# Slot bookkeeping for the weight ring: recording each slot's last user and gating look-ahead reservation on it

A Trainium2 kernel in Tile, reviewed for correctness before it was run.

## The reference

~~~python
import jax
import jax.numpy as jnp
from jax import lax
import numpy as np
D_MODEL = 2048
BATCH = 1
SEQ = 256
DEPTH = 2
LRU_WIDTH = D_MODEL // 2
LRU_HEADS = 4
LRU_BLOCK = LRU_WIDTH // LRU_HEADS
CONV_WIDTH = 4
LRU_C = 8.0
HGRN_WIDTH = D_MODEL // 2
HGRN_EXPAND = 128
HGRN_HEADS = HGRN_WIDTH // HGRN_EXPAND
HGRN_HEAD_V = HGRN_WIDTH // HGRN_HEADS
HGRN_CHUNK = 64
ATTN_HEADS = 16
HEAD_DIM = D_MODEL // ATTN_HEADS
ROPE_DIM = HEAD_DIM // 4
ROPE_THETA = 500000.0
DILATED_GROUPS = ((128, 1), (512, 4), (2048, 16))
DSWA_BLOCK = 128
D_FF = 4 * D_MODEL
NORM_EPS = 1e-6
N_EVEN = (DEPTH + 1) // 2
N_ODD = DEPTH // 2
IN_SPLITS = (LRU_WIDTH, 2 * LRU_WIDTH, 2 * LRU_WIDTH + HGRN_WIDTH,
             2 * LRU_WIDTH + 2 * HGRN_WIDTH, 2 * LRU_WIDTH + 3 * HGRN_WIDTH)
IN_COLS = 2 * LRU_WIDTH + 4 * HGRN_WIDTH
kernel_name = 'hybrid_rglru_hgrn2_dilated_swa'
F32 = jnp.float32
def rms_norm(x, gain):
    xf = x.astype(F32)
    y = xf * lax.rsqrt(jnp.mean(xf * xf, axis=-1, keepdims=True) + NORM_EPS)
    return (y * gain.astype(F32)).astype(x.dtype)
def causal_depthwise_conv(x, w, b):
    out = lax.conv_general_dilated(
        x, w[:, None, :].astype(x.dtype), window_strides=(1,),
        padding=[(CONV_WIDTH - 1, 0)], dimension_numbers=('NWC', 'WIO', 'NWC'),
        feature_group_count=x.shape[-1])
    return out + b.astype(x.dtype)
def rg_lru(xb, w_a, b_a, w_i, b_i, lam):
    bsz, seq, _ = xb.shape
    xf = xb.astype(F32)
    xh = xf.reshape(bsz, seq, LRU_HEADS, LRU_BLOCK)
    r = jax.nn.sigmoid(jnp.einsum('bshi,hij->bshj', xh, w_a.astype(F32)).reshape(bsz, seq, LRU_WIDTH)
                       + b_a.astype(F32))
    i = jax.nn.sigmoid(jnp.einsum('bshi,hij->bshj', xh, w_i.astype(F32)).reshape(bsz, seq, LRU_WIDTH)
                       + b_i.astype(F32))
    log_a = -LRU_C * r * jax.nn.softplus(-lam.astype(F32))
    a = jnp.exp(log_a)
    u = jnp.sqrt(-jnp.expm1(2.0 * log_a)) * (i * xf)
    def combine(left, right):
        a_l, h_l = left
        a_r, h_r = right
        return a_l * a_r, a_r * h_l + h_r
    _, h = lax.associative_scan(combine, (a, u), axis=1)
    return h
def hgrn2(q_raw, f_raw, v_raw, g_raw, lower_bound, g_norm):
    bsz, seq, _ = q_raw.shape
    n_chunks = seq // HGRN_CHUNK
    q = jax.nn.silu(q_raw.astype(F32))
    fz = f_raw.astype(F32)
    log_f = jnp.log(lower_bound + (1.0 - lower_bound) * jax.nn.sigmoid(fz))
    k = (1.0 - lower_bound) * jax.nn.sigmoid(-fz)
    def to_chunks(t, d):
        return t.reshape(bsz, n_chunks, HGRN_CHUNK, HGRN_HEADS, d).transpose(1, 0, 3, 2, 4)
    xs = (to_chunks(q, HGRN_EXPAND), to_chunks(k, HGRN_EXPAND),
          to_chunks(log_f, HGRN_EXPAND), to_chunks(v_raw.astype(F32), HGRN_HEAD_V))
    causal = jnp.tril(jnp.ones((HGRN_CHUNK, HGRN_CHUNK), dtype=bool))[None, None, :, :, None]
    def chunk_step(state, inp):
        qc, kc, gc, vc = inp
        b = jnp.cumsum(gc, axis=2)
        b_last = b[:, :, -1:, :]
        o_inter = jnp.einsum('bhtk,bhkv->bhtv', qc * jnp.exp(b), state)
        decay = jnp.exp(jnp.where(causal, b[:, :, :, None, :] - b[:, :, None, :, :], -jnp.inf))
        scores = jnp.einsum('bhtk,bhsk,bhtsk->bhts', qc, kc, decay)
        o_intra = jnp.einsum('bhts,bhsv->bhtv', scores, vc)
        new_state = (jnp.exp(b_last[:, :, 0, :])[..., None] * state
                     + jnp.einsum('bhsk,bhsv->bhkv', kc * jnp.exp(b_last - b), vc))
        return new_state, o_inter + o_intra
    state0 = jnp.zeros((bsz, HGRN_HEADS, HGRN_EXPAND, HGRN_HEAD_V), F32)
    _, o = lax.scan(chunk_step, state0, xs)
    o = o.transpose(1, 0, 3, 2, 4).reshape(bsz, seq, HGRN_HEADS, HGRN_HEAD_V)
    o = o * lax.rsqrt(jnp.mean(o * o, axis=-1, keepdims=True) + NORM_EPS)
    o = o.reshape(bsz, seq, HGRN_WIDTH) * g_norm.astype(F32)
    return o * jax.nn.silu(g_raw.astype(F32))
def recurrent_mixers(h, w_in, conv_w, conv_b, w_a, b_a, w_i, b_i, lam, lower_bound, g_norm, w_out):
    proj = h @ w_in
    x_lru, y_lru, q_h, f_h, v_h, g_h = jnp.split(proj, list(IN_SPLITS), axis=-1)
    lru = rg_lru(causal_depthwise_conv(x_lru, conv_w, conv_b), w_a, b_a, w_i, b_i, lam)
    lru = lru * jax.nn.gelu(y_lru.astype(F32), approximate=True)
    hg = hgrn2(q_h, f_h, v_h, g_h, lower_bound, g_norm)
    mixed = jnp.concatenate([lru, hg], axis=-1).astype(h.dtype)
    return mixed @ w_out
def partial_rope(t, positions):
    half = ROPE_DIM // 2
    inv_freq = 1.0 / (ROPE_THETA ** (jnp.arange(half, dtype=F32) * (2.0 / ROPE_DIM)))
    ang = positions.astype(F32)[:, :, None, None] * inv_freq
    cos, sin = jnp.cos(ang), jnp.sin(ang)
    t1 = t[..., :half]
    t2 = t[..., half:ROPE_DIM]
    return jnp.concatenate([t1 * cos - t2 * sin, t2 * cos + t1 * sin, t[..., ROPE_DIM:]], axis=-1)
def dilated_branch(q, k, v, window, dilation):
    bsz, seq, nh, hd = q.shape
    n_dist = window // dilation
    qb = DSWA_BLOCK
    length = seq // dilation
    nb = -(-length // qb)
    lp = nb * qb
    groups = bsz * dilation
    def to_sub(t):
        t = t.reshape(bsz, length, dilation, nh, hd).transpose(0, 2, 3, 1, 4).reshape(groups, nh, length, hd)
        t = jnp.pad(t, ((0, 0), (0, 0), (0, lp - length), (0, 0)))
        return t.reshape(groups, nh, nb, qb, hd)
    def band(t):
        prev = jnp.pad(t, ((0, 0), (0, 0), (1, 0), (0, 0), (0, 0)))[:, :, :-1]
        return jnp.concatenate([prev, t], axis=3)
    def from_sub(t):
        t = t.reshape(groups, nh, lp, -1)[:, :, :length]
        return t.reshape(bsz, dilation, nh, length, -1).transpose(0, 3, 1, 2, 4).reshape(bsz, seq, nh, -1)
    qs = to_sub(q)
    kb = band(to_sub(k))
    vb = band(to_sub(v))
    s = jnp.einsum('ghnqd,ghnkd->ghnqk', qs, kb)
    qi = jnp.arange(qb)[:, None]
    kj = jnp.arange(2 * qb)[None, :]
    dist = qi - kj + qb
    key_idx = jnp.arange(nb)[:, None, None] * qb - qb + kj[None]
    mask = (dist >= 0) & (dist <= n_dist) & (key_idx >= 0)
    s = jnp.where(mask, s, -jnp.inf)
    m = jnp.max(s, axis=-1)
    p = jnp.exp(s - m[..., None])
    l = jnp.sum(p, axis=-1)
    o = jnp.einsum('ghnqk,ghnkd->ghnqd', p, vb)
    return from_sub(m), from_sub(l), from_sub(o)
def dilated_attention(h, positions, w_qkv, w_o):
    bsz, seq, _ = h.shape
    qkv = (h @ w_qkv).astype(F32).reshape(bsz, seq, 3, ATTN_HEADS, HEAD_DIM)
    q = partial_rope(qkv[:, :, 0], positions) * (HEAD_DIM ** -0.5)
    k = partial_rope(qkv[:, :, 1], positions)
    v = qkv[:, :, 2]
    branches = [dilated_branch(q, k, v, w, d) for (w, d) in DILATED_GROUPS]
    m_max = branches[0][0]
    for br in branches[1:]:
        m_max = jnp.maximum(m_max, br[0])
    w0 = jnp.exp(branches[0][0] - m_max)
    num = w0 * branches[0][2]
    den = w0 * branches[0][1]
    for m_b, l_b, o_b in branches[1:]:
        w_b = jnp.exp(m_b - m_max)
        num = num + w_b * o_b
        den = den + w_b * l_b
    out = (num / den).reshape(bsz, seq, D_MODEL).astype(h.dtype)
    return out @ w_o
def squared_relu_mlp(h, w1, w2):
    return jnp.square(jax.nn.relu(h @ w1)) @ w2
def setup_inputs(seed: int = 0) -> dict:
    key = jax.random.key(seed)
    ks = jax.random.split(key, 20)
    def nrm(k, shape, scale):
        return jax.random.normal(k, shape, F32) * scale
    x = nrm(ks[0], (BATCH, SEQ, D_MODEL), 1.0)
    positions = jnp.broadcast_to(jnp.arange(SEQ, dtype=jnp.int32), (BATCH, SEQ))
    norm_mix = 1.0 + nrm(ks[1], (DEPTH, D_MODEL), 0.05)
    norm_mlp = 1.0 + nrm(ks[2], (DEPTH, D_MODEL), 0.05)
    final_norm = 1.0 + nrm(ks[3], (D_MODEL,), 0.05)
    rec_w_in = nrm(ks[4], (N_EVEN, D_MODEL, IN_COLS), D_MODEL ** -0.5)
    rec_conv_w = nrm(ks[5], (N_EVEN, CONV_WIDTH, LRU_WIDTH), CONV_WIDTH ** -0.5)
    rec_conv_b = nrm(ks[6], (N_EVEN, LRU_WIDTH), 0.01)
    lru_w_a = nrm(ks[7], (N_EVEN, LRU_HEADS, LRU_BLOCK, LRU_BLOCK), LRU_BLOCK ** -0.5)
    lru_b_a = nrm(ks[8], (N_EVEN, LRU_WIDTH), 0.01)
    lru_w_i = nrm(ks[9], (N_EVEN, LRU_HEADS, LRU_BLOCK, LRU_BLOCK), LRU_BLOCK ** -0.5)
    lru_b_i = nrm(ks[10], (N_EVEN, LRU_WIDTH), 0.01)
    a_pow_c = jax.random.uniform(ks[11], (N_EVEN, LRU_WIDTH), F32, minval=0.9, maxval=0.999)
    a_base = a_pow_c ** (1.0 / LRU_C)
    lru_lambda = jnp.log(a_base) - jnp.log1p(-a_base)
    hgrn_lb_logits = nrm(ks[12], (DEPTH + 1, HGRN_WIDTH), 0.5)
    hgrn_g_norm = 1.0 + nrm(ks[13], (N_EVEN, HGRN_WIDTH), 0.05)
    rec_w_out = nrm(ks[14], (N_EVEN, D_MODEL, D_MODEL), D_MODEL ** -0.5)
    attn_w_qkv = nrm(ks[15], (N_ODD, D_MODEL, 3 * D_MODEL), D_MODEL ** -0.5)
    attn_w_o = nrm(ks[16], (N_ODD, D_MODEL, D_MODEL), D_MODEL ** -0.5)
    mlp_w1 = nrm(ks[17], (DEPTH, D_MODEL, D_FF), D_MODEL ** -0.5)
    mlp_w2 = nrm(ks[18], (DEPTH, D_FF, D_MODEL), D_FF ** -0.5)
    return {'x': x, 'positions': positions, 'norm_mix': norm_mix, 'norm_mlp': norm_mlp,
            'final_norm': final_norm, 'rec_w_in': rec_w_in, 'rec_conv_w': rec_conv_w,
            'rec_conv_b': rec_conv_b, 'lru_w_a': lru_w_a, 'lru_b_a': lru_b_a,
            'lru_w_i': lru_w_i, 'lru_b_i': lru_b_i, 'lru_lambda': lru_lambda,
            'hgrn_lb_logits': hgrn_lb_logits, 'hgrn_g_norm': hgrn_g_norm,
            'rec_w_out': rec_w_out, 'attn_w_qkv': attn_w_qkv, 'attn_w_o': attn_w_o,
            'mlp_w1': mlp_w1, 'mlp_w2': mlp_w2}
def reference(x, positions, norm_mix, norm_mlp, final_norm, rec_w_in, rec_conv_w, rec_conv_b,
              lru_w_a, lru_b_a, lru_w_i, lru_b_i, lru_lambda, hgrn_lb_logits, hgrn_g_norm,
              rec_w_out, attn_w_qkv, attn_w_o, mlp_w1, mlp_w2):
    lower_bounds = jnp.cumsum(jax.nn.softmax(hgrn_lb_logits.astype(F32), axis=0), axis=0)
    h = x
    for layer in range(DEPTH):
        hn = rms_norm(h, norm_mix[layer])
        j = layer // 2
        if layer % 2 == 0:
            mix = recurrent_mixers(hn, rec_w_in[j], rec_conv_w[j], rec_conv_b[j], lru_w_a[j],
                                   lru_b_a[j], lru_w_i[j], lru_b_i[j], lru_lambda[j],
                                   lower_bounds[layer], hgrn_g_norm[j], rec_w_out[j])
        else:
            mix = dilated_attention(hn, positions, attn_w_qkv[j], attn_w_o[j])
        h = h + mix
        h = h + squared_relu_mlp(rms_norm(h, norm_mlp[layer]), mlp_w1[layer], mlp_w2[layer])
    return rms_norm(h, final_norm)
_drawn_inputs = setup_inputs
def setup_inputs(seed=0):
    import zlib
    import numpy as np
    out = dict(_drawn_inputs(seed))
    spreads = {}
    factors = {'rec_conv_b': 3.025, 'lru_b_a': 64.0, 'lru_b_i': 58.083, 'hgrn_lb_logits': 3.279}
    for name, (base, spread) in spreads.items():
        noise = np.random.default_rng([zlib.crc32(name.encode()), seed]).standard_normal(out[name].shape)
        drawn = base * np.exp(spread * noise) if base else spread * noise
        out[name] = jnp.asarray(drawn.astype(out[name].dtype))
    for name, factor in factors.items():
        out[name] = (out[name] * factor).astype(out[name].dtype)
    return out
~~~

## The kernel before

This version read memory that it had not written, or went out of bounds:

~~~text
RuntimeError: Attempt to read data for sbuf tensor low0_56 (id: 8) accessed memory that's potentially conflicting with
  - raw0_55 (line 40, id: 7)
~~~

Parts that the change does not touch are left out, as marked.

~~~python
import math
from contextlib import ExitStack
import numpy as np
import concourse.bass as bass
import concourse.tile as tile
from concourse import mybir
from concourse._compat import with_exitstack
F32 = mybir.dt.float32
F32R = mybir.dt.float32r
BF16 = mybir.dt.bfloat16
I32 = mybir.dt.int32
I8 = mybir.dt.int8
AF = mybir.ActivationFunctionType
OP = mybir.AluOpType
AX = mybir.AxisListType
PSUM = bass.MemoryType.PSUM
P = 128
S = 256
D = 2048
KB = D // P
EPS = 1e-6
LEVELS = (1, 2, 4, 8, 16, 32, 64)
NLEV = len(LEVELS)
COLS = {}
# ... lines 25 to 30 left out
NCOL = _at
TC_ID, TC_LNC, TC_FREQ = 0, 128, 512
NTAB = 528
@with_exitstack
def trunk_kernel(ctx, tc, head, x, xtok, xback, cols, tab, masks, pos, fin, w_in, w_gate, w_out, w_qkv, w_o, w1, w2, out):
    nc = tc.nc
    pool = lambda name, bufs=1, **kw: ctx.enter_context(tc.tile_pool(name=name, bufs=bufs, **kw))
    nc.alloc_sbuf_tensor("arena", [P, RING * 2048], F32, side="right")
    base = nc.sbuf_top
    place = lambda name, dtype, n: nc.alloc_sbuf_tensor_at(f"{name}{n}", [P, 2048], dtype, offset=base + n * 8192)[:, :]
    ring = [(place("raw", F32, n), place("low", F32R, n)) for n in range(RING)]
    cst = pool("cst")
    act = pool("act")
    whi = pool("whi", 3)
    tmp = pool("tmp", 2)
# ... lines 46 to 63 left out
    V, A, T = InOrder(nc.vector), InOrder(nc.scalar), nc.tensor
    xall = act.tile([P, KB * S], F32, name="xall")
    xres = xall.rearrange("p (j d) -> p j d", j=2)
    bufa = act.tile([P, KB, 2 * S], F32R, name="bufa")
    class Chunks:
        def __init__(self):
            self.tiles = [act.tile([P, 4, 2 * S], F32R, name=f"bufb{n}") for n in range(4)]
# ... lines 71 to 80 left out
    opening = openers.enter_context(tc.tile_pool(name="opening", bufs=1))
    head_in = opening.tile([P, 8 * (S + 512) + P], F32, name="both_in")
# ... lines 83 to 85 left out
    x_in = opening.tile([P, 8, S], F32, name="x_in")
    units = []
    made = {}
    loads, casts = [], []
    def plan(src, n):
        units.extend((src, i) for i in range(n))
    wider = lambda src, i: src is w1 and i % 16 == 8 and i != 8
    order_of = lambda src, i: ORDERS[3 if wider(src, i) else 0 if src is w1 and i not in (0, 64) or src is w_o and not i
                                     else 2 if src is w2 and i == 120 else 1]
    def plan2(src, i):
        for what, u in order_of(src, i):
            units.append((src, None if u is None else i + u, what, i))
    for g, step in enumerate(ORDER.split()):
        if step[0] == "G":
            units.append((w_gate, int(step[1])))
        else:
            units.extend((w_in, 4 * PLACE[step] + i) for i in range(4))
    units.extend((w_out, 4 * n + g) for n in range(2) for g in (2, 3, 0, 1))
    plan2(w_out, 8)
    for layer in range(2):
        if layer:
            for i in range(0, 48, 8):
                plan2(w_qkv, i)
            plan2(w_o, 0)
            plan2(w_o, 8)
        for q in range(4):
            for src in (w1, w2):
                for n in range(0, 4, 2):
                    plan2(src, layer * 64 + q * 16 + 4 * n)
    at = [0, 0, 4]
    def slot():
        ring.append(ring.pop(0))
        return ring[-1]
    seeds = []
    class Weights:
        def __init__(self, raw, step=2048, lo=None):
            self.raw = raw and raw[0]
            self.hi = whi.tile([P, 2048], F32R, name="hi")
            self.lo = (lo or raw)[1]
            for at in range(0, 2048, step) if step else ():
                self.split(at, step)
        def split(self, at, n, w=None):
            h, l = self.part(at, n)
            if w is None:
                w = self.raw[:, at:at + n]
            elif len(w.shape) > 2:
                h, l = (t.rearrange("p (k c) -> p k c", c=512) for t in (h, l))
            casts[:] = [after(A.copy(h, w), seeds + casts)]
# ... lines 134 to 140 left out
        def part(self, at, n):
            return self.hi[:, at:at + n], self.lo[:, at:at + n]
    def fetch():
        u = at[0]
        if u >= len(units):
            return
        at[0] += 1
        src, i = units[u][:2]
        while at[2] <= u:
            reserve()
        with stream():
            held.update(have.pop(u))
            if len(units[u]) > 2:
                combine(u, *units[u])
                return
            made[u] = Weights(held["w"], 2048 if src is w_in else 1024)
    held, have, queue = {}, {}, []
    def reserve():
        u = at[2]
        if u >= len(units):
            return
        at[2] += 1
        got = have[u] = {}
        src, i, what, i0 = (units[u] + (None, None))[:4]
        def load(name, j, home=None):
            got[name] = slot() if home is None else (home.tile([P, 2048], F32, name="bufb2" if home is act else name),)
            queue[:] = [after(nc.sync.dma_start(got[name][0], src[j]), queue)]
            return queue
        with stream():
            if what is None:
                loads[:] = load("w", i)
            elif what == "t1":
                load("t1", i, both)
                load("a", i0)
            elif what in ("n", "d", "e2"):
                load(what, i)
            elif what == "e1":
                load("e1", i, act)
            if what is not None and what[0] in "te" and what != "e3":
                got["lo"] = slot()
            if u + 1 < len(units) and units[u + 1][2:3] == ("t2",):
                load("c", i0 + 5)
    turned_h = []
    first_sum = []
    def combine(u, src, i, what, i0):
        def add(to, x, y):
            return V.tensor_tensor(held[to][0], held[x][0], held[y][0], OP.add)
        if what == "t1":
            held["s"] = (both.tile([P, 2048], F32, name="s"),)
            i = add("s", "a", "t1")
            first_sum[:] = [after(i, [])]
            if src is w_qkv and i0 == 8:
                after(i, [made[u - 1].ins.name])
        def make(step=2048):
            if what[0] == "e":
                make_more(u, src, what, i0)
                return
            made[u] = Weights(held[{"t1": "s", "t2": "s", "t3": "t1", "t4": "s"}.get(what, what)], step,
                              held["lo"] if what[0] == "t" else None)
        if what == "n" and src is w2 and i0 % 16 == 0 and i == i0 + 6:
            make()
            for name in turned_h:
                tc.add_manual_dep(made[u].ins, name, NOSYNC, reason="order on one engine")
            return
        ahead = units[u + 1][2:3] if u + 1 < len(units) else ()
        if ahead == ("t2",):
            nc.gpsimd.dma_start(held["t1"][0], src[i0 + 5], accum_op=OP.add)
            if (src is w2 and (i0 == LATE_SUM or i0 % 16 == 0)) or (src is w1 and i0 == 64):
                make()
                after(add("s", "s", "c"), [made[u].ins.name])
                return
            add("s", "s", "c")
        make()
        if what == "c":
            nc.gpsimd.dma_start(held["s"][0], src[i0 + 1], accum_op=OP.add)
    def make_more(u, src, what, i0):
        made[u] = Weights(None, 0, held["e2" if what == "e3" else "lo"])
        more, = held["e1"]
        sums_, other = more[:, :1024], more[:, 1024:]
        if what == "e1":
            made[u].split(0, 1024, sums_)
            V.tensor_tensor(sums_, sums_, other, OP.add)
            made[u].split(1024, 1024, sums_)
            nc.gpsimd.dma_start(other, src[i0 + 6][:, 1024:], accum_op=OP.add)
        elif what == "e2":
            raw = held["e2"][0]
            V.tensor_tensor(sums_, sums_, raw[:, 1024:], OP.add)
            made[u].split(1024, 1024, raw[:, 1024:])
            made[u].split(0, 1024, sums_)
            nc.gpsimd.dma_start(sums_, src[i0 + 6][:, :1024], accum_op=OP.add)
        elif what == "e3":
            made[u].split(0, 1024, other)
            made[u].split(1024, 1024, held["e2"][0][:, :1024])
        else:
            made[u].split(0, 1024, sums_)
    def fetch_first():
        for u in range(4):
            at[0] += 1
            if u < 2:
                made[u] = Weights(None, 0, slot())
                m = u + 1
                for k in range(4 * u, 4 * u + 4, m):
                    piece = slice(at_head(k), at_head(k + m) if k else S + 512 + KB)
                    nc.sync.dma_start(head_in[:, piece], head[:, piece])
                    for i in range(k, k + m):
                        args = (bufa[:, i], block_in(i)[:, :S], gains0[:, i:i + 1])
                        if i:
                            split_to(*args)
                        else:
                            V.tensor_scalar(bufa[:, 0, :S], block_in(0)[:, :S], gains0[:, :1], None, op0=OP.mult)
                        made[u].split((i - 4 * u) * 512, 512, block_in(i)[:, None, S:])
                        if not i:
                            low_to(*args)
                continue
            src, i = units[u]
            made[u] = Weights(slot(), 0)
            r = made[u].raw
            nc.sync.dma_start(x_in[:, 4 * u - 8:4 * u - 4], x[:, 4 * u - 8:4 * u - 4])
            n = 1024 if u == 2 else 2048
            for m in range(0, 2048, n):
                nc.sync.dma_start(r[:, m:m + n], src[i][:, m:m + n])
            step = 1 if u == 2 else 2
            for m in range(0, 4, step):
                for k in range(4 * u + m, 4 * u + m + step):
                    args = (bufa[:, k], x_in[:, k - 8], gains0[:, k:k + 1])
                    after(high_to(*args), casts if u == 3 else ())
                    low_to(*args)
                made[u].split(512 * m, 512 * step)
    ticks, lanes, lows = [], {}, []
    def settle():
        with stream():
            while lows:
                lows.pop(0)()
    def unit(src, i):
        settle()
        u = at[1]
        assert units[u][0] is src and units[u][1] in (None, i), (u, i)
        at[1] += 1
        if u + 2 >= at[0]:
            fetch()
        while src is not w_in and at[2] < len(units) and at[2] <= u + (3 if units[at[2]][0] is w_out else 5):
            reserve()
        return made.pop(u)
    chain = []
    def mm(*args, **kw):
        chain[:] = [after(T.matmul(*args, **kw), chain)]
    def turn(out_, in_):
        chain[:] = [after(T.transpose(out_, in_, ident), chain)]
    later, turns, steps = [], [], []
    def flush(due=None):
        todo = later[:due]
        del later[:due]
        for f in todo:
# ... lines 294 to 300 left out
    def after(ins, names):
        ins = getattr(ins, "ins", ins)
        for n in names:
            tc.add_manual_dep(ins, n, NOSYNC, reason="order on one engine")
# ... lines 305 to 307 left out
    spare = cst.tile([P, 1], F32, name="spare")
    def lut(out_, in_, func, **kw):
        i = A.activation(out_, in_, func, **kw)
        if luts["kind"] != tables[func]:
            luts.update(kind=tables[func], before=luts["now"], now=[])
        luts["now"].append(after(i, luts["now"][:1] or luts["before"]))
        return i
    def direct(p, w, jobs):
# ... lines 316 to 332 left out
    c_ = cst.tile([P, NCOL + 34], F32, name="c_")[:, :NCOL]
    col = lambda n, i=0, w=1: c_[:, COLS[n][0] + i:COLS[n][0] + i + w]
    ones = tmp.tile([P, ONES], F32, name="nr", bufs=1)[:, :P]
    V.memset(ones, 1.0)
    lut(spare, ones[:, :1], AF.Exp)
    warm = psc.tile([P, P], F32, name="po", bufs=1)
    for _ in range(WARM):
        T.matmul(warm, ones, ones, start=True, stop=True)
    with tc.high_priority():
        fetch_first()
        nc.sync.dma_start(c_, cols)
    opened = [made[3].ins.name]
    tab_ = cst.tile([P, NTAB], F32, name="tab_")
    msk = cst.tile([P, NLEV + 2, P], I8, name="msk")
    ident = tab_[:, TC_ID:TC_ID + P]
    lnc = tab_[:, TC_LNC:TC_LNC + 384]
    epsc = cst.tile([P, 1], F32, name="epsc")
    V.memset(epsc, EPS)
    class Norm:
        def __init__(self, next=True):
            self.next = next
            self.ss = tmp.tile([P, 2, 4], F32, name="ss", bufs=2)
        def add(self, j, n, at=0, m=512, to=None):
            q = tmp.tile([P, S], F32, name="z").bitcast(BF16)
            A.activation(q[:, :m], xres[:, j, n * 512 + at:n * 512 + at + m], AF.Square,
                         accum_out=self.ss[:, j, n:n + 1] if to is None else to)
        def mean(self):
            m = tmp.tile([P, 2], F32, name="nm2", bufs=2)
# ... lines 361 to 367 left out
    def rstd(nrm):
        r = tmp.tile([P, 2], F32, name="nr2", bufs=2)
        rsqrt(r, nrm.mean(), 2)
        return r
    def rsqrt(r, v, n):
        t = tmp.tile([P, n], F32, name=f"rs{n}", bufs=2)
# ... lines 374 to 379 left out
    def tokens(src, i0, mov, kgs=(0, 1, 2, 3), by_k=False, behind=(), then=()):
        ps = [pmm.tile([P, 512], F32, name="p") for _ in range(2)]
        for g in kgs:
            w = unit(src, i0 + g)
            opens, ends = g == kgs[0], g == kgs[-1]
            hi, lo = ([t[:, i * 512:i * 512 + 512] for i in range(4)] for t in (w.hi, w.lo))
            xs = lambda i, j, at=0: mov[:, 4 * g + i, at + j * P:at + j * P + P]
            if by_k:
                for i in range(4):
                    if ends and i == 1:
                        chain.extend(behind)
                    if src is w_in and not ends:
                        parts = [(j, *p) for p in ((0, hi[i]), (S, hi[i]), (0, lo[i])) for j in range(2)]
                    else:
                        parts = [(j, *p) for j in range(2) for p in ((0, hi[i]), (0, lo[i]), (S, hi[i]))]
                        if opens and not i:
                            parts.insert(1, parts.pop(3))
                    for n, (j, at_, w_) in enumerate(parts):
                        mm(ps[j], xs(i, j, at_), w_, start=opens and not i and at_ == 0 and w_ is hi[0],
                           stop=ends and i == 3 and not any(p[0] == j for p in parts[n + 1:]))
                    if i % 2 and ticks:
                        tick(ticks.pop(0))
            else:
                for j in range(2):
                    if ends and not j:
                        chain.extend(behind)
                    parts = [(i, *p) for i in range(4) for p in ((0, hi[i]), (S, hi[i]))]
                    parts += [(i, 0, lo[i]) for i in range(4)]
                    for n, (i, at_, w_) in enumerate(parts):
                        mm(ps[j], xs(i, j, at_), w_, start=opens and not n, stop=ends and n == 11)
                    if ticks:
                        tick(ticks.pop(0))
            turn_some(1)
            for f in steps.pop(0) if steps else ():
                f()
            for m in then[kgs.index(g)] if then else ():
                mixed_forms(m)
        return ps
    def tick(which):
        for name in which.strip("."):
            if name not in "ab":
                settle()
            with urgent():
                while lanes[name] and next(lanes[name][0], True):
                    lanes[name].pop(0)
        settle()
    def tokens_group(step, rt=None, by_k=False, behind=()):
        ticks[:] = TICKS.get(step, "").split()
        ps = tokens(w_in, 4 * PLACE[step], bufa, by_k=by_k)
        v = vgs.tile([P, 2, 512], F32, name="tk", bufs=7)
        with urgent():
# ... lines 431 to 434 left out
    vgs = mixers.enter_context(tc.tile_pool(name="vgs", bufs=1))
    wk = mixers.enter_context(tc.tile_pool(name="wk", bufs=2))
    fetch()
    halfs = [after(nc.sync.dma_start(xres[:, 0], xtok[:, 0]), loads)]
    m = tmp.tile([P, 2], F32, name="nm2", bufs=2)
    squares = act.tile([P, 8, S], F32, name="bufb3")
# ... lines 441 to 444 left out
    vfirst = tokens_group("v0", by_k=True, behind=halfs[1:])
    load = after(nc.sync.dma_start(xres[:, 1], xback), loads)
    for d, f in ((tab_, tab), (msk[:, :NLEV], masks)):
        load = after(nc.sync.dma_start(d, f), [load])
    square(1)
    V.tensor_scalar(m, m, 1.0 / D, EPS, op0=OP.mult, op1=OP.add)
    rt = tmp.tile([P, 2], F32, name="nr2", bufs=2)
# ... lines 452 to 454 left out
    sp = cst.tile([P, 8], F32, name="sp")
    lam = col("lam", 0, 8)
    e1 = cst.tile([P, 8], F32, name="e1")
    e2 = cst.tile([P, 8], F32, name="e2")
    e3 = cst.tile([P, 8], F32, name="e3")
    after(V.scalar_tensor_tensor(e1, lam, -1.0, lam, op0=OP.mult, op1=OP.min), opened)
    lut(e1, e1, AF.Exp)
    V.tensor_scalar(e2, e1, 2.0, None, op0=OP.add)
    V.reciprocal(e2, e2)
    V.tensor_tensor(e1, e1, e2, OP.mult)
    V.tensor_tensor(e2, e1, e1, OP.mult)
    V.memset(e3, 1.0 / 17)
    for d in (15, 13, 11, 9, 7, 5, 3, 1):
        V.tensor_tensor(e3, e3, e2, OP.mult)
        V.tensor_scalar(e3, e3, 1.0 / d, None, op0=OP.add)
    V.tensor_tensor(e3, e3, e1, OP.mult)
    after(V.tensor_scalar(sp, lam, -1.0, 0.0, op0=OP.mult, op1=OP.max), opened)
    V.scalar_tensor_tensor(sp, e3, 2.0, sp, op0=OP.mult, op1=OP.add)
    sp8 = cst.tile([P, 8], F32, name="sp8")
    V.tensor_scalar(sp8, sp, -8.0, None, op0=OP.mult)
    sp4 = cst.tile([P, 8], F32, name="sp4")
    V.tensor_scalar(sp4, sp, -4.0, None, op0=OP.mult)
    lb = cst.tile([P, 8], F32, name="lb")
    omlb = cst.tile([P, 8], F32, name="omlb")
    ex = cst.tile([P, 24], F32, name="ex")
# ... lines 480 to 491 left out
    def rotary():
        room = wk.tile([P, 128], F32, name="room", bufs=1)
# ... lines 494 to 496 left out
        cosT, sinT = (cst.tile([P, 2, 32], F32, name=name) for name in ("cosT", "sinT"))
# ... lines 498 to 501 left out
        MAGIC = 12582912.0
# ... lines 503 to 510 left out
        PI = float(np.nextafter(np.float32(math.pi), np.float32(0)))
# ... lines 512 to 524 left out
    def turned(name, tiles, at, back=False):
        p = psc.tile([P, 2, S], F32, name=name, bufs=2 if name == "pl" else 1)
# ... lines 527 to 531 left out
    def hgrn(c2):
        g, at = c2 // 2, 2 * (c2 % 2)
        bank = "pt" if at else "pd"
        heads = (2 * c2, 2 * c2 + 1)
        slot = 2048 * (c2 % 2)
        qk = xall[:, slot:slot + 1024].rearrange("p (t h s) -> p t h s", h=2, t=2)
        view = lambda t, at_, *dims: bass.AP(tensor=t.tensor, offset=t.offset + at_, ap=[list(t.ap[0])] + [list(d) for d in dims])
        queries = view(qk, 0, (S, 2), (2 * S + P, 2), (1, P))
        keys = (qk[:, 1, :, :P], qk[:, 0, :, P:])
        f = xall[:, slot + 1024:slot + 1536].rearrange("p (h s) -> p h s", h=2)
        by_half = lambda t: t.rearrange("p h (j s) -> p h j s", j=2)
        rest = [slot + 1536]
        p = turned(bank, [done[f"q{g}"]] * 2, (at, at + 1))
        lut(queries, by_half(p), AF.Sigmoid)
# ... lines 546 to 554 left out
        kc = wk.tile([P, 2, P], F32, name="kc", bufs=2)
# ... lines 556 to 560 left out
        st = wk.tile([P, 2, 3, P], F32, name="st", bufs=2)
# ... lines 562 to 569 left out
        near = wk.tile([P, 2, 2, P], F32R, name="near", bufs=2)
# ... lines 571 to 575 left out
        while True:
            yield
            if c == 1:
                pd = psc.tile([P, 2, 2, P], F32, name=bank, bufs=1)
            pl = psc.tile([P, 2, P], F32, name="pl", bufs=2)
            if c == 1:
                for to, parts in ((pd, (high, low)), (pl, (near[:, 0], near[:, 1]))):
                    for n, part in enumerate(parts):
                        mm(to, ones_r, part, start=not n, stop=n == 1)
                V.tensor_tensor(own, pd, ident[:, None, None, :].to_broadcast([P, 2, 2, P]), OP.mult)
            elif c == P:
                for h in range(2):
                    mm(pl[:, h], qk[:, 1, h, :P], qk[:, 1, h, P:], start=True, stop=True)
# ... lines 589 to 612 left out
        po = psc.tile([P, 2, 2, P], F32, name=bank, bufs=1)
# ... lines 614 to 618 left out
        if not at:
            roots[g] = wk.tile([P, 8], F32, name="hs", bufs=2)
        o = wk.tile([P, 2, 2, P], F32, name="ho", bufs=4)
# ... lines 622 to 628 left out
    def finish(g, half):
        if not half:
            hs = roots[g]
            V.tensor_scalar(hs, hs, 1.0 / P, EPS, op0=OP.mult, op1=OP.add)
            roots[g] = wk.tile([P, 8], F32, name="hr", bufs=2)
# ... lines 634 to 636 left out
        for at in pair_:
            o, z = outs[4 * g + at], done[f"g{g}"][:, :, at * P:at * P + P]
            s = tmp.tile([P, S], F32, name="z").rearrange("p (j c) -> p j c", j=2)
# ... lines 640 to 646 left out
        if g and not half:
            bufb.tiles[3] = act.tile([P, 4, 2 * S], F32R, name="bufb3")
# ... lines 649 to 652 left out
    xc = wk.tile([P, 8, S], F32, name="xc", bufs=1)
    ones_r = wk.tile([P, P], F32R, name="ones_r", bufs=1)
# ... lines 655 to 667 left out
    def lru_gates(gp):
        w = unit(w_gate, gp)
        room = rooms[gp] = act.tile([P, 8, S], F32, name="bufb3")
        for m in range(4):
            b = 4 * gp + m
            p = psc.tile([P, 512], F32, name="pl", bufs=2) if m % 2 else pmm.tile([P, 512], F32, name="p")
# ... lines 674 to 700 left out
    def lru_gelu(n):
        y = done[f"y{n}"]
        q = outs[f"y{n}"] = vgs.tile([P, 2, 512], F32, name="tk", bufs=7)
# ... lines 704 to 734 left out
    def open_pairs(layer):
        pool_ = pairs.enter_context(tc.tile_pool(name=f"pair{layer}", bufs=1))
        return pool_, pool_.tile([P, 4, 2, 512], F32R, name="formh")
    def close_mixers():
        nonlocal both, formx, pair, formh
        mixers.close()
        both = ctx.enter_context(tc.tile_pool(name="both", bufs=1))
        formx = both.tile([P, 4, 2, 512], F32R, name="formx")
# ... lines 743 to 750 left out
    def part_forms(f, k, m, at, src):
        hi, lo = (f[:, k:k + m, h].rearrange("p m (f c) -> p m f c", f=4)[:, :, at] for h in range(2))
        A.copy(hi, src)
        V.tensor_tensor(lo, src, hi.bitcast(F32), OP.subtract)
    def combos(s1, s2, s3, s4, a11, a21, a12, a22):
        V.tensor_tensor(s1, a21, a22, OP.subtract)
# ... lines 757 to 767 left out
    def to_features(n, gname, forms=None):
        def work(half):
            k = 4 * n + 2 * half
            with urgent():
                p = psc.tile([P, 2, S], F32, name="pl", bufs=2)
# ... lines 773 to 779 left out
                z = pair.tile([P, 2, 2, P], F32, name="y4" if half else "y21")
# ... lines 781 to 791 left out
    def mixed_forms(m):
        z = pair.tile([P, 2, 2, P], F32, name="y1", bufs=2)
# ... lines 794 to 798 left out
    def more_forms(m):
        z = pair.tile([P, 2, 2, P], F32, name="y1", bufs=2)
# ... lines 801 to 805 left out
        homes = [(bufb.tiles[n][:, 0:4:2], src[:, 2 * n:2 * n + 2]) for n in range(2)] if m else [(bufa[:, 0:8:2], src)]
        for home, v in homes:
            A.copy(home[..., P:S], v)
        for home, v in homes:
            V.tensor_tensor(home[..., S + P:], v, home[..., P:S].bitcast(F32), OP.subtract)
    def out_project(src, gname, kgs=None):
        nrm = Norm()
        if src is w_out:
            for n in range(2):
                then = (((), (), (0,), (1,)), ((2,), (3,), (), ()))[n]
                add_res(tokens(src, 4 * n, bufb, kgs, then=then), n, nrm)
                to_features(n, gname, formx)
            second(0, 2, nrm, 1.0, -1.0, lambda n: to_features(n, gname, None), None, src)
# ... lines 819 to 822 left out
    def blocks(src, i0, n0, mov, forms, events, final):
        plain = lambda j, k: (mov[:, k, j * P:j * P + P], mov[:, k, S + j * P:S + j * P + P])
        form = lambda f, k: (forms[:, k, 0, f * P:f * P + P], forms[:, k, 1, f * P:f * P + P])
        if src is w_o:
            home = {0: bufa, 3: bufb}
            form = lambda f, k: [home[f][:, 2 * k, at:at + P] if f in home else formx[:, k, at // S, f * P:f * P + P]
                                 for at in (P, S + P)]
        side = {"a": lambda i: plain(0, 2 * i), "d": lambda i: plain(0, 2 * i + 1), "t4": lambda i: plain(1, 2 * i + 1),
                "t1": lambda i: form(3, i), "t2": lambda i: form(0, i), "t3": lambda i: form(1, i),
                "c": lambda i: form(2, i)}
        alpha, delta, gamma = (pmm.tile([P, 512], F32, name="p") for _ in range(3))
        beta = psc.tile([P, 512], F32, name=("pd" if i0 % 16 else "pt") if src is w_qkv else "po" if n0 else "pt" if src is w_o else "pd", bufs=1)
        bank = {"a": beta, "t1": alpha, "t2": beta, "c": alpha, "t3": beta, "d": gamma, "t4": beta}
        sums = {(0, 0): gamma, (0, 1): beta, (1, 0): alpha, (1, 1): delta}
        opened = []
        def more(f, i):
            home = bufb if i else bufa
            return [home[:, 2 * f, at:at + P] for at in (P, S + P)]
        extra = {"e1": ((alpha, 1024, lambda i: more(3, i)), (beta, 0, lambda i: plain(0, 8 + 2 * i))),
                 "e2": ((alpha, 1024, lambda i: more(2, i)), (beta, 0, lambda i: more(0, i))),
                 "e3": ((beta, 0, lambda i: more(1, i)), (gamma, 1024, lambda i: plain(0, 9 + 2 * i))),
                 "e4": ((beta, 0, lambda i: plain(1, 9 + 2 * i)),)}
        def times(bank, w, get, at=0, m=512, out_=None, terms=4):
            out_ = bank if out_ is None else out_
            parts = [(i, k, 0) for i in range(terms) for k in range(2)] + [(i, 0, 1) for i in range(terms)]
            for n, (i, k, low) in enumerate(parts):
                mm(out_, get(i)[k], w.part(i * 512 + at, m)[low], start=not any(b is bank for b in opened),
                   stop=n == 3 * terms - 1, skip_group_check=True)
                opened.append(bank)
        def seed(to, bank):
            with urgent():
                seeds[:] = [after(A.copy(to, bank), [])]
            opened.append(to)
        order = order_of(src, i0 + 4 * n0)
        ends = {(0, 0): ("d", "e3", 0), (0, 1): ("t4", "e4", 0), (1, 0): ("c", "e2", 1), (1, 1): (1,)}
        ends = {at: max(m for m, (what, u) in enumerate(order) if (u // 4 if what == "n" else what) in by)
                for at, by in ends.items()}
# ... lines 860 to 863 left out
        for m, (what, u) in enumerate(order):
            w = unit(src, None if u is None else i0 + 4 * n0 + u)
            due = len(later)
            if what in extra:
                for bank_, at, get in extra[what]:
                    times(bank_, w, get, at, terms=2)
            elif what == "t4" and src is w2 and i0 + 4 * n0 == 120:
                times(beta, w, side[what], 0, S, beta[:, :S])
                final(0, 1, beta)
                rest = psc.tile([P, 512], F32, name="pt", bufs=1)
                times(rest, w, side[what], S, S, rest[:, :S])
                events["rest"](rest[:, :S])
            elif what != "n":
                times(bank[what], w, side[what])
                if what == "a":
                    seed(gamma, beta)
                elif what == "t1":
                    seed(delta, alpha)
                elif what in events:
                    events[what](bank[what])
            else:
                n, g = divmod(u, 4)
                for j in range(2):
                    times(sums[n, j], w, lambda i, j=j, g=g: plain(j, 4 * g + i))
                    if ends[n, j] == m:
                        final(n, j, sums[n, j])
                    if not j and not n and wider(src, i0 + 4 * n0):
                        flush(due)
                        due = 0
                flush(due)
            if what in ("c", "e2", "t4", "e4") and (what, src, i0 + 4 * n0) != ("t4", w2, 120):
                finish_sums(m)
            turn_some()
            for f in steps.pop(0) if steps else ():
                f()
    def to_h(n, tiles):
        def work():
            ps = []
            turned_h.clear()
            for y in tiles:
                ps.append(psc.tile([P, 4, P], F32, name="pl", bufs=2))
# ... lines 905 to 924 left out
    def first(i0, n0):
        keep, tiles = {}, {}
        def u2(bank):
            with urgent():
                keep["y2"] = pair.tile([P, 512], F32, name="y2")
# ... lines 930 to 941 left out
        def final(n, j, bank):
            with urgent():
                if (n, j) == (1, 1):
                    keep["y4"] = pair.tile([P, 512], F32, name="y4")
                    A.copy(keep["y4"], bank)
                elif not n:
                    y = pair.tile([P, 512], F32, name="y21" if j else "y1", bufs=1 if j else 2)
                    relu2(0, j, y, bank)
                else:
                    y = keep["y2"]
                    V.tensor_tensor(y, bank, y, OP.subtract)
                    relu2(n, j, y, y)
        blocks(w1, i0, n0, bufa, formx, {"t2": u2, "t3": u3}, final)
        if n0:
            bufb.tiles[2] = act.tile([P, 4, 2 * S], F32R, name="bufb2")
    def second(i0, n0, nrm, r2, r2n, done, gains, src=w2):
        def to_x(bank, j, n, r, last):
            at = slice(n * 512, n * 512 + 512)
            with urgent():
                r = r if isinstance(r, float) else r[:, j:j + 1]
                V.scalar_tensor_tensor(xres[:, j, at], bank, r, xres[:, j, at], op0=OP.mult, op1=OP.add)
                if nrm and last:
                    nrm.add(j, n, 0, S if ending and (j, n) == (1, LAST) else 512)
        ending = nrm and not nrm.next
        ends = {}
        def rest(bank):
            x_ = xres[:, 1, LAST * 512 + S:LAST * 512 + 512]
            with urgent():
                V.scalar_tensor_tensor(x_, bank, r2[:, 1:2], x_, op0=OP.mult, op1=OP.add)
                q = tmp.tile([P, S], F32, name="z")
                V.scalar_tensor_tensor(q, x_, 1.0, x_, op0=OP.mult, op1=OP.mult, accum_out=nrm.rest)
        if ending and n0:
            nrm.rest = tmp.tile([P, 2], F32, name="r2n", bufs=2)[:, :1]
# ... lines 975 to 979 left out
        def u3(bank):
            to_x(bank, 1, n0 + 1, r2n, True)
            done(n0 + 1)
        blocks(src, i0, n0, bufb, formh,
               {"t2": u2, "t3": u3, **ends},
               lambda n, j, b: to_x(b, j, n0 + n, r2, (n, j) != (1, 1)))
        done(n0)
    def mlp(layer, nrm, nxt, gname):
        fing = []
        def gains():
            for n, name in enumerate(("y1", "y1", "y2", "y4")):
                fing.append(pair.tile([P, 512], F32, name=name, bufs=2 if n < 2 else 1))
# ... lines 992 to 994 left out
        r2n = tmp.tile([P, 2], F32, name="r2n", bufs=2)
        V.tensor_scalar(r2n, r2, -1.0, None, op0=OP.mult)
        if not gname:
            after(lut(spare, epsc, AF.Abs_reciprocal_sqrt), casts)
        steps[:] = [[] for _ in range(5 if layer else 24)] + [[lambda: more_forms(0)], [], [lambda: more_forms(1)]]
        for q in range(4):
            ends = nxt if q == 3 else None
            def done(n):
                if ends is None:
                    return
                if gname:
                    to_features(n, gname, formx if n < 2 else None)
                elif n != LAST:
                    def gain(n=n, at=slice(n * 512, n * 512 + 512)):
                        for j in range(2):
# ... lines 1010 to 1017 left out
            for n in (0, 2):
                second(layer * 64 + q * 16, n, ends, r2, r2n, done, gains if ends and not gname and not n else None)
        return fing
    nrm = out_project(w_out, "nmlp0", (2, 3, 0, 1))
# ... lines 1022 to 1024 left out
    vgs = mixers.enter_context(tc.tile_pool(name="vgs1", bufs=1))
    wk = mixers.enter_context(tc.tile_pool(name="wk2", bufs=2))
    def rope(t):
        t = t.rearrange("p j (h d) -> p j h d", d=P)
        a = tmp.tile([P, S], F32, name="z").rearrange("p (j h d) -> p j h d", j=2, h=4)
# ... lines 1030 to 1038 left out
    def columns(i0, name, bufs, turned=False, behind=lambda: None):
        v = vgs.tile([P, 2, 2, 512], F32, name=name, bufs=bufs)
# ... lines 1041 to 1069 left out
    def attend(hd, z):
# ... lines 1071 to 1073 left out
        def turned():
            with urgent():
                p = psc.tile([P, 512], F32, name="pl", bufs=2)
# ... lines 1077 to 1080 left out
        def scores():
            with urgent():
                ps_ = psc.tile([P, 384], F32, name="pl", bufs=2)
                mm(ps_[:, :P], q[:, :P], k[:, :P], start=True, stop=True)
                mm(ps_[:, P:], q[:, P:], k, start=True, stop=True)
                s = wk.tile([P, 384], F32, name="as", bufs=2)
                V.scalar_tensor_tensor(s, ps_, P ** -0.5, lnc, op0=OP.mult, op1=OP.add)
                nm = wk.tile([P, 2], F32, name="nm", bufs=2)
                ll = wk.tile([P, 2], F32, name="ll", bufs=2)
# ... lines 1090 to 1097 left out
        def weights():
            s = made_s.pop(hd)
            with urgent():
                pt = psc.tile([P, 384], F32, name="pl", bufs=2)
# ... lines 1102 to 1105 left out
                else:
                    if hd % 4 == 0:
                        held_t[hd // 4] = vgs.tile([P, 4, 512], F32, name="qk", bufs=2)
# ... lines 1109 to 1111 left out
        def mixed(name="po", bufs=1):
            vg, st = vgroups[hd // 8], made_t.pop(hd)
            if hd == 8:
                bufb.tiles[2] = act.tile([P, 4, 2 * S], F32R, name="bufb2")
            if hd == 12:
                bufb.tiles[3] = act.tile([P, 4, 2 * S], F32R, name="bufb3")
            vs = slice((hd % 8) * P, (hd % 8) * P + P)
            with urgent():
                po = psc.tile([P, S], F32, name=name, bufs=bufs)
# ... lines 1121 to 1136 left out
    room = act.tile([P, 4, 512], F32, name="bufb3")
    sums = act.tile([P, 4, 2 * S], F32, name="bufb2")
    with urgent():
        rt = rstd(nx1)
        rtn = tmp.tile([P, 2], F32, name="r2n", bufs=2)
# ... lines 1142 to 1170 left out
    with urgent():
        for j in range(2):
            m = tmp.tile([P, 1], F32, name="fm", bufs=2)
            r = tmp.tile([P, 1], F32, name="fr", bufs=2)
            t = tmp.tile([P, 1], F32, name="ft", bufs=2)
# ... lines 1176 to 1184 left out
            h = tmp.tile([P, 2], F32, name="nr2", bufs=2)[:, :1]
# ... lines 1186 to 1220 left out
LAST = 2
LATE_SUM = 56
PRIO = 150
RING = 6
URGENT = 400
ORDER = "v0 x0 x1 q0 G0 f0 q1 f1 G1 v1 g0 y0 g1 y1"
TICKS = {
# ... lines 1228 to 1239 left out
PLACE = {step: n for n, step in enumerate(step for step in ORDER.split() if step[0] != "G")}
WARM = 10
ONES = 240
PLACES = ((2, 3, 5, 6), (2, 5, 8, 9), (3, 7, 10, 11), (4, 9, 12, 13))
LAST_HEAD = (4, 8, 11, 13)
LINE = 64
SCRATCH = 4096
_A = (("t1", 4), ("a", 0))
_B = (("t2", 5), ("c", None))
_C = (("t3", None), ("d", 1), ("n", 2), ("t4", None), ("n", 3))
_E = (("e1", 2),) + _A + (("n", 7), ("e2", 6)) + _B + (("e3", None), ("t3", None), ("d", 1), ("e4", None), ("n", 3), ("t4", None))
ORDERS = (_A + (("n", 6),) + _B + (("n", 7),) + _C, _A + (("n", 7),) + _B + (("n", 6),) + _C,
          _A + (("n", 7),) + _B + (("n", 6), ("t3", None), ("d", 1), ("n", 2), ("n", 3), ("t4", None)),
          _E)
NOSYNC = mybir.DependencyInfo(mybir.DependencyClass.NoSync, mybir.DependencyReason.DATA)
# ... lines 1255 to 1276 left out
PAIRED = (0, 2, 4, 6, 1, 3, 5, 7) + tuple(range(8, KB))
# ... lines 1278 to 1326 left out
def kernel(**inputs):
# ... lines 1328 to 1332 left out
    for name, a in _layout(inputs).items():
        arrays[f"in_{name}"] = a
        args.append(nc.dram_tensor(f"in_{name}", a.shape, mybir.dt.from_np(a.dtype), kind="ExternalInput").ap())
    args.append(nc.dram_tensor("out_0", (P, 2, D), F32, kind="ExternalOutput").ap())
# ... lines 1337 to 1342 left out
~~~

## The change

The weight ring has six 8 KiB slots, each seen as a raw F32 tensor and as an F32R low-part tensor on the same bytes. The change records the last unit that needs each slot and lets the look-ahead in `unit` reserve only when the slots it would take belong to units already multiplied. An assertion in `slot` guards the remaining paths, and `needed` says how many slots a unit's reservation takes at most. Loads are still issued up to five units ahead where the ring has room.

~~~diff
--- before.py
+++ after.py
@@ -112,9 +112,12 @@
             for src in (w1, w2):
                 for n in range(0, 4, 2):
                     plan2(src, layer * 64 + q * 16 + 4 * n)
     at = [0, 0, 4]
-    def slot():
+    users = [-1] * RING
+    def slot(user):
+        assert users[0] < at[1]
+        users[:] = users[1:] + [user]
         ring.append(ring.pop(0))
         return ring[-1]
     seeds = []
     class Weights:
@@ -154,33 +157,38 @@
                 combine(u, *units[u])
                 return
             made[u] = Weights(held["w"], 2048 if src is w_in else 1024)
     held, have, queue = {}, {}, []
+    def needed(u):
+        what, then = ((units[v][2:3] or (None,))[0] if v < len(units) else None for v in (u, u + 1))
+        return {"t1": 2, "e2": 2, "e3": 0}.get(what, 1) + (then == "t2")
     def reserve():
         u = at[2]
         if u >= len(units):
             return
         at[2] += 1
         got = have[u] = {}
         src, i, what, i0 = (units[u] + (None, None))[:4]
-        def load(name, j, home=None):
-            got[name] = slot() if home is None else (home.tile([P, 2048], F32, name="bufb2" if home is act else name),)
+        def load(name, j, home=None, user=u):
+            got[name] = slot(user) if home is None else (home.tile([P, 2048], F32, name="bufb2" if home is act else name),)
             queue[:] = [after(nc.sync.dma_start(got[name][0], src[j]), queue)]
             return queue
         with stream():
             if what is None:
                 loads[:] = load("w", i)
             elif what == "t1":
                 load("t1", i, both)
-                load("a", i0)
-            elif what in ("n", "d", "e2"):
+                load("a", i0, None, next(v for v in range(u, len(units)) if units[v][2] == "a"))
+            elif what == "e2":
+                load(what, i, None, next(v for v in range(u, len(units)) if units[v][2] == "e3"))
+            elif what in ("n", "d"):
                 load(what, i)
             elif what == "e1":
                 load("e1", i, act)
             if what is not None and what[0] in "te" and what != "e3":
-                got["lo"] = slot()
+                got["lo"] = slot(u)
             if u + 1 < len(units) and units[u + 1][2:3] == ("t2",):
-                load("c", i0 + 5)
+                load("c", i0 + 5, None, u + 2)
     turned_h = []
     first_sum = []
     def combine(u, src, i, what, i0):
         def add(to, x, y):
@@ -236,9 +244,9 @@
     def fetch_first():
         for u in range(4):
             at[0] += 1
             if u < 2:
-                made[u] = Weights(None, 0, slot())
+                made[u] = Weights(None, 0, slot(u))
                 m = u + 1
                 for k in range(4 * u, 4 * u + 4, m):
                     piece = slice(at_head(k), at_head(k + m) if k else S + 512 + KB)
                     nc.sync.dma_start(head_in[:, piece], head[:, piece])
@@ -252,9 +260,9 @@
                         if not i:
                             low_to(*args)
                 continue
             src, i = units[u]
-            made[u] = Weights(slot(), 0)
+            made[u] = Weights(slot(u), 0)
             r = made[u].raw
             nc.sync.dma_start(x_in[:, 4 * u - 8:4 * u - 4], x[:, 4 * u - 8:4 * u - 4])
             n = 1024 if u == 2 else 2048
             for m in range(0, 2048, n):
@@ -277,9 +285,10 @@
         assert units[u][0] is src and units[u][1] in (None, i), (u, i)
         at[1] += 1
         if u + 2 >= at[0]:
             fetch()
-        while src is not w_in and at[2] < len(units) and at[2] <= u + (3 if units[at[2]][0] is w_out else 5):
+        while (src is not w_in and at[2] < len(units) and at[2] <= u + (3 if units[at[2]][0] is w_out else 5)
+               and users[needed(at[2]) - 1] < u):
             reserve()
         return made.pop(u)
     chain = []
     def mm(*args, **kw):
~~~

## The check

The check is the build for the chip, then a run in the instruction-level simulator with its race detector on. The run must end, and the outputs must be finite and agree with the reference within bounds. The ways it can end:

A. it passes
B. a data race: two accesses to the same memory (SBUF, PSUM or DRAM) that nothing orders, a PSUM bank conflict among them
C. a semaphore race: a wait that different increments can meet, or an increment or clear that is not ordered with a wait and can change what the wait sees
D. deadlock or hang: instructions wait on each other for ever, whether the build finds the cycle, the simulator stops, or the run times out
E. NaN or inf turns up in an output or on the way
F. wrong values: finite, but they differ from the reference by more than the check allows
G. a read of memory that was never written or still holds another tile's data, or an access out of bounds
H. the build refuses the kernel: no space, an operand or instruction that the hardware rules do not allow, or a check of the builder such as low-precision accumulation
I. the chip stops the program with an error

## The review, before the run

**The earlier fault.** Units 0 to 57 take one slot each. From 58 on, `t1` takes two (`a`, then `lo`), and the `n` before `t2` takes two (itself, then `c`). In the old code, unit 66 reserves unit 71 with the queue at [65,66,67,68,70,69]. It pops 65 and then 66, although unit 66's matmuls are not yet issued. Unit 66 holds allocation 66, which is slot 0, matching `low0` against `raw0`. The new condition has `users[1]=66 < 66` false, so that reservation waits for unit 67.

**Eleven-unit orders.** After unit 68 the queue is [68,70,69,71,73,72] with `at[2]=73`. After unit 79 it is [79,81,80,82,84,83] with `at[2]=84`. The pattern repeats with period 11, and every popped user is below the current unit. `ORDERS[0]`, `[1]` and `[2]` allocate alike. Safe.

**Weakness of the guard.** `users[0] < at[1]` admits the current unit, and `users[needed-1]` ignores earlier entries in an unsorted queue. Neither weakness is reached below.

**Thirteen-unit order (base 80).**
- `e2` (84) is reserved at unit 81, popping 78, 79 and 80. The queue becomes [82,81,83,87,84,86].
- `t2` (85) is forced by `fetch` at unit 83 and pops 82.
- `e3` has `needed` 0, so the test reads `users[-1]`. This only delays it until `fetch` forces it at unit 85, and it allocates nothing.
- `e4` (90) is forced at unit 88 and pops 87.
- After unit 92 the queue is [92,94,93,95,97,96], the periodic state again.

The assertion never fires and no live slot is popped.

**Last users.** `a` is last read as the low part of unit `a`. `c` is unit u+2 in every order. The `e2` slot lives until `e3`. All three are recorded correctly.

**w_in phase and gates.** There is one slot per unit with look-ahead two. G0 at 16 and G1 at 29 reserve ahead with `users[0]` at most 15 and 28. Safe.

**Other buffers.** `t1`, `s` and the `bufb2` tile for `e1` come from pools. `e1` is now reserved around the preceding block's `t3`, still after the previous `second` has issued its reads. The sync-queue chain is unchanged, so no new cycle appears. `whi` has three buffers for u, u+1 and u+2.

**Least trusted place: `e3` in `make_more`.** The old run stopped at about unit 66. The first `wider` block (w1, i=24) comes later, so that run never judged this code. For `e3` the low part is the `e2` slot itself: `Weights(None, 0, held["e2" if what == "e3" else "lo"])`. The code then runs:

`made[u].split(0, 1024, other)`
`made[u].split(1024, 1024, held["e2"][0][:, :1024])`

The first split writes `lo[:, 0:1024]`. `place` puts raw n and low n at the same offset, so those are the bytes of `raw[:, 0:1024]`. The second split then reads `raw[:, :1024]` as its source. Nothing consumed that half earlier, because `e2` read only `raw[:, 1024:]`.

Low writes that were deferred and run first in, first out would not help, since the second subtraction still reads `raw[:, :1024]` after the first has overwritten it. `e1` also needs immediate lows, because it changes `sums_` in place between its two splits. The reverse order of the `e3` splits would have been safe.

With the visible code, the simulator should refuse a read of a raw ring tensor whose bytes now belong to its low twin. That is the same kind of message as before, with the names exchanged. The new `users` record protects the slot from other units, not from its own two views.

The doubt is the omitted tail of `split`, which could order the low writes differently. If ownership were not checked, the values would be wrong: the C half would be replaced by a rounding residue.

Chances: A 23%, B 4%, C 1%, D 3%, E 1%, F 6%, G 59%, H 2%, I 1%.

Forecast: G

## The result

The version read memory that it had not written, or went out of bounds.

~~~text
RuntimeError: Attempt to read data for sbuf tensor raw2_59 (id: 11) accessed memory that's potentially conflicting with
  - low2_60 (line 40, id: 12)
~~~

## The repair

A later version passed the same check. Against the failing version:

~~~diff
--- before.py
+++ after.py
@@ -223,28 +223,28 @@
             nc.gpsimd.dma_start(held["s"][0], src[i0 + 1], accum_op=OP.add)
     def make_more(u, src, what, i0):
         made[u] = Weights(None, 0, held["e2" if what == "e3" else "lo"])
         more, = held["e1"]
         sums_, other = more[:, :1024], more[:, 1024:]
         if what == "e1":
             made[u].split(0, 1024, sums_)
             V.tensor_tensor(sums_, sums_, other, OP.add)
             made[u].split(1024, 1024, sums_)
-            nc.gpsimd.dma_start(other, src[i0 + 6][:, 1024:], accum_op=OP.add)
+            nc.gpsimd.dma_start(other, src[i0 + 6][:, :1024], accum_op=OP.add)
         elif what == "e2":
             raw = held["e2"][0]
-            V.tensor_tensor(sums_, sums_, raw[:, 1024:], OP.add)
-            made[u].split(1024, 1024, raw[:, 1024:])
+            V.tensor_tensor(sums_, sums_, raw[:, :1024], OP.add)
+            made[u].split(1024, 1024, raw[:, :1024])
             made[u].split(0, 1024, sums_)
-            nc.gpsimd.dma_start(sums_, src[i0 + 6][:, :1024], accum_op=OP.add)
+            nc.gpsimd.dma_start(sums_, src[i0 + 6][:, 1024:], accum_op=OP.add)
         elif what == "e3":
             made[u].split(0, 1024, other)
-            made[u].split(1024, 1024, held["e2"][0][:, :1024])
+            made[u].split(1024, 1024, held["e2"][0][:, 1024:])
         else:
             made[u].split(0, 1024, sums_)
     def fetch_first():
         for u in range(4):
             at[0] += 1
             if u < 2:
                 made[u] = Weights(None, 0, slot(u))
                 m = u + 1
                 for k in range(4 * u, 4 * u + 4, m):
@@ -1303,19 +1303,19 @@
     wq = n(a["attn_w_qkv"][0])
     q_, k_, v_ = (toks(wq[:, at:at + 2048], PAIRED) for at in (0, 2048, 4096))
     w_qkv = [v_[:8]]
     for g in range(0, 16, 4):
         w_qkv += [q_[g:g + 4], k_[g:g + 4]]
     w_qkv.append(v_[8:])
     def by_rows(t):
         t = t.reshape(16, P, 4, 512).copy()
         both = np.stack([t[10], t[14]], axis=1)
-        t[10], t[14] = (both[:, :, k::2].reshape(P, 4, 512) for k in range(2))
+        t[10], t[14] = (both[:, ::1 - 2 * k, k::2].reshape(P, 4, 512) for k in range(2))
         return t.reshape(16, P, 2048)
     w1 = [toks(n(w)[:, q * 2048:q * 2048 + 2048], PAIRED) for w in a["mlp_w1"] for q in range(4)]
     w1 = np.concatenate(w1[:1] + [by_rows(w) for w in w1[1:]])
     w2 = np.concatenate([toks(n(w)[q * 2048:q * 2048 + 2048], PAIRED) for w in a["mlp_w2"] for q in range(4)])
     xs = n(a["x"]).reshape(2, P, D)
     xback = xs[1, ::-1]
     xf = np.concatenate([xs[0], xback]).reshape(S, KB, P).transpose(2, 1, 0)
     head = np.concatenate([xf[:, :8], fv[:2].reshape(2, P, 4, 512).transpose(1, 0, 2, 3).reshape(P, 8, 512)], axis=2)
     head = np.concatenate([head[:, 0], cols[0], np.zeros((P, P - KB), np.float32), head[:, 1:].reshape(P, -1)], axis=1)
~~~

## Which parts matter

Each of these was run through the same check:

- only the part of the repair at lines 232 to 241 (from `nc.gpsimd.dma_start(other, src[i0 + 6][:, 1024:], accum_op=OP.add)`) of the failing version: gave wrong values ("output 0 (1, 256, 2048): relative error 3.492e-01 (under 2e-2 is asked for); farthest at (0, 93, 1973): -1.754954218864441 for -0.00589720718562603")
- only the part of the repair at lines 1312 to 1312 (from `t[10], t[14] = (both[:, :, k::2].reshape(P, 4, 512) for k in range(2))`) of the failing version: read memory that it had not written, or went out of bounds, as before

## Why

**The fault.** It is in `make_more`, which the change left alone. For `e3` the low part goes into the slot that `e2` was loaded into:

`made[u] = Weights(None, 0, held["e2" if what == "e3" else "lo"])`

`place` puts `raw` n and `low` n at the same `offset=base + n * 8192`, so the low view of that slot is the same bytes as its raw view. Then two lines run:

`made[u].split(0, 1024, other)`
`made[u].split(1024, 1024, held["e2"][0][:, :1024])`

The first writes the low part into columns 0 to 1023 of the slot. The second takes its source from columns 0 to 1023 of the raw view. The `e2` step had used only `raw[:, 1024:]`, so the first half was still needed when the low part overwrote it. The simulator refuses that read.

**The slot number fits.** Allocation a lies in slot a mod 6.
- There are 58 units before the first `plan2`: 12 steps of 4, two gates, and 8 units of `w_out`. Each takes one slot.
- Each eleven-unit block takes eleven slots. Six such blocks come before the first `wider` one (w_out 8; w1 0 and 8; w2 0 and 8; w1 16). The `wider` block, w1 24, therefore starts at allocation 124.
- In it, the low slot of `e1` is 124, `a` is 125, the low slot of `t1` is 126, `n` is 127 and the `e2` load is 128.
- 128 mod 6 is 2.

The message names `raw2` as read and `low2` as the conflicting tensor. The earlier failure was in slot 0, with the names the other way round. This version got past it and reached code that the earlier run had not judged.

**The repair.** Call the quarters of the two source tiles A and C (tile 10, even and odd rows) and B and D (tile 14, even and odd). The failing layout stores the second fetched tile as C then D. The repair stores it as D then C, through `::1 - 2 * k` in `by_rows`.

In `make_more`, `e2` now uses `raw[:, :1024]` and `e3` reads `raw[:, 1024:]`. The first `e3` split overwrites a half that is already spent. The second reads the half that its own low part will replace, as an ordinary unit does.

The two `accum_op=OP.add` loads are swapped so that `other` still becomes B+D and `sums_` still becomes A+B+C+D.

**What the runs of parts show.** The lines in `make_more` alone remove the refused read. They then give wrong values (relative error 3.492e-01), because C and D are exchanged while the host still stores C first. The layout line alone changes nothing about the read. Together they pass, so this is a cure and not a silencing.

By the code, the `e3` line is the one that moves the offending read, and the other lines keep the arithmetic; they were not run apart. By the visible code, exchanging the two `e3` splits would be a smaller repair: the low part would first land on the spent half. Not run.

**Not settled.** The tail of `split` is left out, so the runs do not show whether the copy to the high part or the subtraction for the low part made the refused read. Either way the source had been overwritten by then.

## On a chip

By the code it would do harm on a chip too: `raw` and `low` of one slot are the same bytes, so the second `e3` split would take, in its copy or in its subtraction, the low residue of B+D where C should be. The products would be wrong, and nothing in the printed code would report it. This rests on the code alone; no chip run is shown.

## The review in hindsight

The forecast and the cause were both right. The deciding step was to leave the new bookkeeping once it was closed and read the code that the earlier run had never reached: "The old run stopped at about unit 66. The first `wider` block (w1, i=24) comes later". From there it set the raw and low views of one slot side by side and saw that `e2` read only `raw[:, 1024:]`. Its remark that "The new `users` record protects the slot from other units, not from its own two views" is the fault in one sentence. Its clearing of the `slot` assertion also held, since the program was built and simulated up to this read.

One real flaw is in "**Thirteen-unit order (base 80).**" Unit 80 is where w1 i=8 starts, which `wider` excludes; the first thirteen-unit block starts at unit 124. The ring pattern repeats every eleven units, so the conclusion survived. With the true base, the `e2` load is allocation 128, and the review could have named slot 2 in advance.

## What to carry to other kernels

Where two views share the same bytes and one is written from the other in place, check before each piece is written that the columns it overwrites have been read by everything that needs them, or are that piece's own source. A record of slot users guards against other units and says nothing about order inside one unit. When a change clears an early stop, read the code that the stopped run never reached. If a repair changes which half is read, the host layout and every consumer must change together: here one part alone gave wrong values and the other left the fault.
